# A change to a kernel

A Trainium2 kernel in Tile. Each change is traced through the code before it is run; then its result is given, and at the end why.

## The reference

~~~python
import math
import jax, jax.numpy as jnp
from jax import lax
import numpy as np
D_MODEL = 2048
BATCH = 1
SEQ = 256
DEPTH = 1
DEC_BATCH = 8
DEC_SEQ = 8
PAST_LEN = 2048
PAGE_SIZE = 128
RET_WIDTH = D_MODEL // 2
SGU_WIDTH = D_MODEL - RET_WIDTH
RET_HEADS = 8
RET_DK = RET_WIDTH // RET_HEADS
RET_DV = RET_WIDTH // RET_HEADS
SGU_GROUPS = 8
SGU_CH = SGU_WIDTH // SGU_GROUPS
CHUNK = 128
D_FF = 4 * D_MODEL
IN_WIDTH = 4 * RET_WIDTH + 2 * SGU_WIDTH
ROPE_THETA = 10000.0
EPS = 1e-6
kernel_name = "hybrid_retention_sgu_decoder_step"
def rmsnorm(x, g):
    xf = x.astype(jnp.float32)
    y = xf * lax.rsqrt(jnp.mean(xf * xf, axis=-1, keepdims=True) + EPS) * g.astype(jnp.float32)
    return y.astype(x.dtype)
def layernorm(x, g, b):
    xf = x.astype(jnp.float32)
    mu = jnp.mean(xf, axis=-1, keepdims=True)
    var = jnp.mean(jnp.square(xf - mu), axis=-1, keepdims=True)
    y = (xf - mu) * lax.rsqrt(var + EPS)
    if g is not None:
        y = y * g.astype(jnp.float32) + b.astype(jnp.float32)
    return y.astype(x.dtype)
def rotary(x, pos):
    d = x.shape[-1]
    inv = 1.0 / (ROPE_THETA ** (jnp.arange(0, d, 2, dtype=jnp.float32) / d))
    ang = pos.astype(jnp.float32)[:, None] * inv[None, :]
    cos = jnp.cos(ang)[None, :, None, :]
    sin = jnp.sin(ang)[None, :, None, :]
    xf = x.astype(jnp.float32)
    x1, x2 = xf[..., : d // 2], xf[..., d // 2:]
    return jnp.concatenate([x1 * cos - x2 * sin, x1 * sin + x2 * cos], axis=-1)
def retention(q, k, v, s0, clen):
    B, L, H, _ = q.shape
    n = L // clen
    def chunks(t):
        return t.astype(jnp.float32).reshape(B, n, clen, H, t.shape[-1]).transpose(1, 0, 3, 2, 4)
    qc, kc, vc = chunks(q), chunks(k), chunks(v)
    lg = jnp.log(1.0 - jnp.power(2.0, -5.0 - jnp.arange(H, dtype=jnp.float32)))
    idx = jnp.arange(clen, dtype=jnp.float32)
    diff = idx[:, None] - idx[None, :]
    dmask = jnp.where(diff[None] >= 0, jnp.exp(jnp.maximum(diff, 0.0)[None] * lg[:, None, None]), 0.0)
    cross = jnp.exp((idx + 1.0)[None, :] * lg[:, None])
    sdec = jnp.exp((clen - 1.0 - idx)[None, :] * lg[:, None])
    cdec = jnp.exp(clen * lg)
    def step(S, inp):
        qb, kb, vb = inp
        scores = jnp.einsum('bhnd,bhmd->bhnm', qb, kb) * dmask[None]
        o = jnp.einsum('bhnm,bhme->bhne', scores, vb) \
            + jnp.einsum('bhnd,bhde->bhne', qb, S) * cross[None, :, :, None]
        S_new = S * cdec[None, :, None, None] \
            + jnp.einsum('bhmd,bhme->bhde', kb * sdec[None, :, :, None], vb)
        return S_new, o
    S, o = lax.scan(step, s0.astype(jnp.float32), (qc, kc, vc))
    o = o.transpose(1, 0, 3, 2, 4).reshape(B, L, H, vc.shape[-1])
    return o, S
def spatial_gate(vn, w_s, b_s, clen):
    B, L, _ = vn.shape
    n = L // clen
    vr = vn.reshape(B, n, clen, SGU_GROUPS, SGU_CH)
    tri = jnp.tril(jnp.ones((clen, clen), dtype=w_s.dtype))
    w = w_s[:, :clen, :clen] * tri[None]
    s = jnp.einsum('gts,bnsgc->bntgc', w, vr) + b_s[:, :clen].T[None, None, :, :, None]
    return s.reshape(B, L, SGU_WIDTH)
def hybrid_layer(x, c, pos, s0, w_ada, b_ada, g_pre_mix, g_post_mix, g_pre_ffn, g_post_ffn,
                 w_in, w_s, b_s, ln_g, ln_b, w_o, w_ff1, w_ff2):
    B, L, _ = x.shape
    dt = x.dtype
    mod = (jax.nn.silu(c.astype(jnp.float32)) @ w_ada.astype(jnp.float32) + b_ada.astype(jnp.float32)).astype(dt)
    sh1, sc1, gt1, sh2, sc2, gt2 = jnp.split(mod[:, None, :], 6, axis=-1)
    h = rmsnorm(x, g_pre_mix) * (1 + sc1) + sh1
    z = h @ w_in
    q, k, v, g, u, vs = jnp.split(z, np.cumsum([RET_WIDTH] * 4 + [SGU_WIDTH])[:].tolist(), axis=-1)
    q = rotary(q.reshape(B, L, RET_HEADS, RET_DK), pos)
    k = rotary(k.reshape(B, L, RET_HEADS, RET_DK), pos) * (RET_DK ** -0.5)
    v = v.reshape(B, L, RET_HEADS, RET_DV)
    clen = min(CHUNK, L)
    o, S = retention(q, k, v, s0, clen)
    o = layernorm(o, None, None).astype(dt).reshape(B, L, RET_WIDTH)
    ret_out = jax.nn.silu(g) * o
    u = jax.nn.gelu(u)
    vn = layernorm(jax.nn.gelu(vs), ln_g, ln_b)
    sgu_out = u * spatial_gate(vn, w_s, b_s, clen)
    m = jnp.concatenate([ret_out, sgu_out], axis=-1) @ w_o
    x = x + gt1 * rmsnorm(m, g_post_mix)
    h2 = rmsnorm(x, g_pre_ffn) * (1 + sc2) + sh2
    f = jnp.square(jax.nn.relu(h2 @ w_ff1)) @ w_ff2
    x = x + gt2 * rmsnorm(f, g_post_ffn)
    return x, S, vn
def setup_inputs(seed: int = 0) -> dict:
    key = jax.random.key(seed)
    ks = jax.random.split(key, 24)
    f32 = jnp.float32
    nrm = lambda k, shape, s: jax.random.normal(k, shape, f32) * s
    return {
        "x_prompt": nrm(ks[0], (BATCH, SEQ, D_MODEL), 1.0),
        "x_sample": nrm(ks[1], (DEC_BATCH, DEC_SEQ, D_MODEL), 1.0),
        "state_ret": nrm(ks[2], (DEPTH, DEC_BATCH, RET_HEADS, RET_DK, RET_DV), 0.1),
        "c_prompt": nrm(ks[3], (BATCH, D_MODEL), 1.0),
        "c_sample": nrm(ks[4], (DEC_BATCH, D_MODEL), 1.0),
        "w_ada": nrm(ks[5], (DEPTH, D_MODEL, 6 * D_MODEL), D_MODEL ** -0.5),
        "b_ada": nrm(ks[6], (DEPTH, 6 * D_MODEL), 0.02),
        "g_pre_mix": 1.0 + nrm(ks[7], (DEPTH, D_MODEL), 0.02),
        "g_post_mix": 1.0 + nrm(ks[8], (DEPTH, D_MODEL), 0.02),
        "g_pre_ffn": 1.0 + nrm(ks[9], (DEPTH, D_MODEL), 0.02),
        "g_post_ffn": 1.0 + nrm(ks[10], (DEPTH, D_MODEL), 0.02),
        "w_in": nrm(ks[11], (DEPTH, D_MODEL, IN_WIDTH), D_MODEL ** -0.5),
        "w_s": nrm(ks[12], (DEPTH, SGU_GROUPS, CHUNK, CHUNK), 0.5 * CHUNK ** -0.5),
        "b_s": 1.0 + nrm(ks[13], (DEPTH, SGU_GROUPS, CHUNK), 0.02),
        "ln_g": 1.0 + nrm(ks[14], (DEPTH, SGU_WIDTH), 0.02),
        "ln_b": nrm(ks[15], (DEPTH, SGU_WIDTH), 0.02),
        "w_o": nrm(ks[16], (DEPTH, RET_WIDTH + SGU_WIDTH, D_MODEL), (RET_WIDTH + SGU_WIDTH) ** -0.5),
        "w_ff1": nrm(ks[17], (DEPTH, D_MODEL, D_FF), D_MODEL ** -0.5),
        "w_ff2": nrm(ks[18], (DEPTH, D_FF, D_MODEL), D_FF ** -0.5),
    }
def reference(x_prompt, x_sample, state_ret, c_prompt, c_sample, w_ada, b_ada, g_pre_mix,
              g_post_mix, g_pre_ffn, g_post_ffn, w_in, w_s, b_s, ln_g, ln_b, w_o, w_ff1, w_ff2):
    pos_prompt = jnp.arange(SEQ, dtype=jnp.int32)
    pos_sample = PAST_LEN + jnp.arange(DEC_SEQ, dtype=jnp.int32)
    yp, ys = x_prompt, x_sample
    sp_list, ss_list, vs_list = [], [], []
    for l in range(DEPTH):
        w = (w_ada[l], b_ada[l], g_pre_mix[l], g_post_mix[l], g_pre_ffn[l], g_post_ffn[l],
             w_in[l], w_s[l], b_s[l], ln_g[l], ln_b[l], w_o[l], w_ff1[l], w_ff2[l])
        s0_prompt = jnp.zeros((BATCH, RET_HEADS, RET_DK, RET_DV), jnp.float32)
        yp, sp, _ = hybrid_layer(yp, c_prompt, pos_prompt, s0_prompt, *w)
        ys, ss, vn_s = hybrid_layer(ys, c_sample, pos_sample, state_ret[l], *w)
        sp_list.append(sp)
        ss_list.append(ss)
        vs_list.append(vn_s)
    state_ret_prompt = jnp.stack(sp_list)
    state_ret_sample = jnp.stack(ss_list)
    sgu_v_sample = jnp.stack(vs_list)
    return (yp, ys, state_ret_prompt, state_ret_sample, sgu_v_sample)
_drawn_inputs = setup_inputs
def setup_inputs(seed=0):
    import zlib
    import numpy as np
    out = dict(_drawn_inputs(seed))
    spreads = {}
    factors = {'g_post_mix': 15.0,
     'g_pre_ffn': 54.34,
     'g_post_ffn': 81.103,
     'b_s': 61.833,
     'ln_g': 24.243,
     'ln_b': 23.996}
    for name, (base, spread) in spreads.items():
        noise = np.random.default_rng([zlib.crc32(name.encode()), seed]).standard_normal(out[name].shape)
        drawn = base * np.exp(spread * noise) if base else spread * noise
        out[name] = __import__('jax').numpy.asarray(drawn.astype(out[name].dtype))
    for name, factor in factors.items():
        out[name] = (out[name] * factor).astype(out[name].dtype)
    return out
~~~

## The kernel

This version passes the check below.

~~~python
import math
from contextlib import ExitStack
import numpy as np
import concourse.bass as bass
from concourse import mybir
from concourse._compat import with_exitstack
F32 = mybir.dt.float32
F32R = mybir.dt.float32r
AF = mybir.ActivationFunctionType
ALU = mybir.AluOpType
P = 128
D = 2048
KB = D // P
TP = 256
NB = 8
NS = 8
TS = NB * NS
T = TP + TS
H = 8
DK = 128
PAST = 2048
FF = 4 * D
NC_FF = 4
EPS = 1e-6
NSLOT = 104
NRAW = 4
NHALF = 3
EXTRA_LAST = 16
EXTRA_G = 1
EXTRA_O = 1
GATE_AT = 14
WL_POOL = 2
NPOOL = 4
NY_PE = 0
NY_G = 4
CHUNKS = [1, 1, 2, 4, 8]
N_ORDER = [40 + i for i in range(8)]
for _h in range(8):
    N_ORDER += [_h, 8 + _h, 16 + _h]
U_ORDER = [32 + i for i in range(8)]
U_EARLY = True
if U_EARLY:
    N_ORDER += U_ORDER
    G_ORDER = [24 + i for i in range(8)]
else:
    G_ORDER = U_ORDER + [24 + i for i in range(8)]
ZT = len(N_ORDER)
def _per_piece(ci):
    return 8 if ci == 0 else 16 // CHUNKS[ci]
def _w_in_pieces():
    out, k0 = [], 0
    for ci, kc in enumerate(CHUNKS):
        nt = _per_piece(ci)
        for q in range(0, ZT, nt):
            out.append((list(range(k0, k0 + kc)), N_ORDER[q : q + nt]))
        k0 += kc
    return out + [(list(range(KB)), [t]) for t in G_ORDER]
def _ada_groups():
    pre, k0 = [], 0
    for kc in CHUNKS:
        if kc == 1:
            pre.append([KB + k0, k0])
        else:
            pre += [[KB + k, KB + k + 1, k, k + 1] for k in range(k0, k0 + kc, 2)]
        k0 += kc
    gt1 = [[2 * KB + 4 * q + j for j in range(4)] for q in range(4)]
    ffn = [[4 * KB + k, 4 * KB + k + 1, 3 * KB + k, 3 * KB + k + 1] for k in range(0, KB, 2)]
    gt2 = [[5 * KB + 4 * q + j for j in range(4)] for q in range(4)]
    return pre, gt1, ffn, gt2
@with_exitstack
def hybrid_step(ctx: ExitStack, tc, A, O):
    nc = tc.nc
    slots = ctx.enter_context(tc.tile_pool(name="slots", bufs=NSLOT))
    wp = ctx.enter_context(tc.tile_pool(name="wp", bufs=2))
    cp = ctx.enter_context(tc.tile_pool(name="cp", bufs=1))
    tp = ctx.enter_context(tc.tile_pool(name="tp", bufs=4))
    ps_acc = ctx.enter_context(tc.tile_pool(name="ps_acc", bufs=4, space=bass.MemoryType.PSUM))
    ps_ada = ctx.enter_context(tc.tile_pool(name="ps_ada", bufs=1, space=bass.MemoryType.PSUM))
    ps_sm = ctx.enter_context(tc.tile_pool(name="ps_sm", bufs=3, space=bass.MemoryType.PSUM))
    uid = [0]
    def nm(s):
        uid[0] += 1
        return f"{s}_{uid[0]}"
    def slot(s="z", dt=F32, shape=(P, T)):
        return slots.tile(list(shape), dt, tag="slot", name=nm(s))
    def small(s="sm"):
        return ps_sm.tile([P, 512], F32, tag="sm", name=nm(s))
    V, S, G, PE = nc.vector, nc.scalar, nc.gpsimd, nc.tensor
    ROT, LNB = V, G
    def tt(out, a, b, op, eng=None):
        (eng or V).tensor_tensor(out=out, in0=a, in1=b, op=op)
    def sam(t):
        return t[:, TP:T].rearrange("p (b s) -> p b s", b=NB)
    def smod(m, f):
        return m[:, f, 1:9].unsqueeze(2).broadcast_to([P, NB, NS])
    eps = cp.tile([P, 1], F32, name="eps")
    V.memset(eps, EPS)
    cT = cp.tile([P, KB, 9], F32, name="cT")
    S.dma_start(cT, A["c"])
    csil = cp.tile([P, KB, 32], F32, name="csil")
    V.memset(csil, 0.0)
    S.activation(csil[:, :, 0:9], cT, AF.Silu)
    warm = cp.tile([P, 1], F32, name="warm")
    S.activation(warm, csil[:, 0, 0:1], AF.Abs_reciprocal_sqrt, bias=eps)
    vec = cp.tile([P, 160], F32, name="vec")
    S.dma_start(vec, A["vec"])
    cst = cp.tile([P, A["cst"].shape[1]], F32, name="cst")
    S.dma_start(cst, A["cst"])
    ident = cst[:, 0:128]
    ones = cst[:, 128:256]
    sel = cst[:, 384:416]
    sdec = cst[:, 272:288]
    crs = cst[:, 288:352].rearrange("p (h s) -> p h s", h=H)
    bm = cst[:, 352:384].rearrange("p (q b) -> p q b", q=4)
    bada = vec[:, 0:96]
    gvec = [vec[:, 96 + 16 * i : 112 + 16 * i] for i in range(4)]
    b1 = cp.tile([P, 96], F32, name="b1")
    V.tensor_scalar_add(b1, bada, 1.0)
    A1, SH1, G1, A2, SH2, G2 = [
        cp.tile([P, KB, 9], F32, name=n) for n in ("A1", "SH1", "G1", "A2", "SH2", "G2")
    ]
    mods = [SH1, A1, G1, SH2, A2, G2]
    def rsqrt_(out, var, n):
        y, a = [slot("rq") if n == T else tp.tile([P, n], F32, tag=f"rq{n}", name=nm("rq")) for _ in range(2)]
        S.activation(y, var, AF.Abs_reciprocal_sqrt, bias=eps)
        V.scalar_tensor_tensor(out=a, in0=y, scalar=-0.5, in1=y, op0=ALU.mult, op1=ALU.mult)
        V.scalar_tensor_tensor(out=a, in0=var, scalar=EPS, in1=a, op0=ALU.add, op1=ALU.mult)
        V.scalar_tensor_tensor(out=out, in0=a, scalar=1.5, in1=y, op0=ALU.add, op1=ALU.mult)
    def mean_part(pm, q, first, last):
        PE.matmul(pm[:, :T], ones, q, start=first, stop=last)
    def mean_rsqrt(parts, pm=None):
        if pm is None:
            pm = small("pm")
            for i, q in enumerate(parts):
                mean_part(pm, q, i == 0, i == len(parts) - 1)
        r = slot("r")
        rsqrt_(r, pm[:, :T], T)
        return r
    ada_piece = [0]
    def ada_group(feats):
        ncol = P * len(feats)
        nk = 2048 // ncol
        acc = None
        for pc in range(KB // nk):
            w = wp.tile([P, 2048], F32, tag="raw", bufs=NRAW, name=nm("adaw"))
            nc.sync.dma_start(w, A["w_ada"][ada_piece[0]])
            ada_piece[0] += 1
            if acc is None:
                acc = ps_ada.tile([P, 512], F32, tag="ada", name=nm("ada"))
            for k in range(nk):
                kb = pc * nk + k
                j = kb % 4
                PE.matmul(
                    acc[32 * j : 32 * j + 32, :ncol],
                    csil[:, kb, :],
                    w[:, k * ncol : (k + 1) * ncol],
                    start=kb < 4,
                    stop=kb >= KB - 4,
                    tile_position=(0, 32 * j),
                )
            if pc == KB // nk - 1:
                nf = len(feats)
                part = wp.tile([P, 512], F32, tag="part", name=nm("part"))
                V.transpose(part[:, :ncol], acc[:, :ncol])
                pv = part[:, :ncol].rearrange("p (i q r) -> p i q r", i=nf, q=4)
                pt = small("adaT")
                for q in range(4):
                    PE.matmul(pt[32 * q : 32 * q + 32, : 9 * nf], sel, pv[:, :, q, 0:9], start=True, stop=True, tile_position=(0, 32 * q))
                for i, f in enumerate(feats):
                    six, kb = f // KB, f % KB
                    src = pt[:, 9 * i : 9 * i + 9]
                    dst = mods[six][:, kb, :]
                    if six in (0, 3):
                        V.tensor_scalar(dst, src, bada[:, f : f + 1], None, op0=ALU.add)
                    else:
                        sc = (b1 if six in (1, 4) else bada)[:, f : f + 1]
                        gi = {1: 0, 2: 1, 4: 2, 5: 3}[six]
                        V.tensor_scalar(dst, src, sc, gvec[gi][:, kb : kb + 1], op0=ALU.add, op1=ALU.mult)
            yield
    def ada_seq(groups):
        for g in groups:
            yield from ada_group(g)
    def steps(it, n):
        for _ in range(n):
            next(it, None)
    def load_w(src, ncol=KB, eng=None):
        w = wp.tile([P, 2048], F32, tag="raw", bufs=NRAW, name=nm("raw"))
        nc.sync.dma_start(w[:, : P * ncol], src)
        blocks = []
        for c0 in range(0, ncol, 8):
            n = P * min(8, ncol - c0)
            wh = wp.tile([P, 1024], F32R, tag="wh", bufs=NHALF, name=nm("wh"))
            wl = wp.tile([P, 1024], F32R, tag="wl", bufs=NHALF, name=nm("wl"))
            r = w[:, P * c0 : P * c0 + n]
            S.copy(wh[:, :n], r)
            tt(wl[:, :n], r, wh[:, :n].bitcast(F32), ALU.subtract, eng)
            for i in range(0, n, P):
                blocks.append((wh[:, i : i + P], wl[:, i : i + P]))
        return blocks
    def mm3(acc, w, a, start, stop):
        wh, wl = w
        ah, al = a
        PE.matmul(acc[:, :T], wh, ah, start=start, stop=False)
        PE.matmul(acc[:, :T], wh, al, start=False, stop=False)
        PE.matmul(acc[:, :T], wl, ah, start=False, stop=stop)
    def new_acc():
        return ps_acc.tile([P, 512], F32, tag="acc", name=nm("acc"))
    def split(src, eng=None):
        hi, lo = slot("hi", F32R), slot("lo", F32R)
        S.copy(hi, src)
        tt(lo, src, hi.bitcast(F32), ALU.subtract, eng)
        return hi, lo
    def modulate(xt, r, Am, Sm, f, eng=None):
        t = slot("mt")
        V.scalar_tensor_tensor(out=t[:, :TP], in0=xt[:, :TP], scalar=Am[:, f, 0:1], in1=r[:, :TP], op0=ALU.mult, op1=ALU.mult)
        eng = eng or G
        tt(t[:, TP:], xt[:, TP:], r[:, TP:], ALU.mult, eng)
        tt(sam(t), sam(t), smod(Am, f), ALU.mult, eng)
        tt(sam(t), sam(t), smod(Sm, f), ALU.add, eng)
        hi, lo = slot("hi", F32R), slot("lo", F32R)
        S.activation(hi[:, :TP], t[:, :TP], AF.Identity, bias=Sm[:, f, 0:1])
        S.copy(hi[:, TP:], t[:, TP:])
        hb = hi.bitcast(F32)
        V.scalar_tensor_tensor(out=lo[:, :TP], in0=t[:, :TP], scalar=Sm[:, f, 0:1], in1=hb[:, :TP], op0=ALU.add, op1=ALU.subtract)
        tt(lo[:, TP:], t[:, TP:], hb[:, TP:], ALU.subtract)
        return hi, lo
    k0s = [sum(CHUNKS[:i]) for i in range(len(CHUNKS))]
    g_pre, g_gt1, g_ffn, g_gt2 = _ada_groups()
    ada_a, ada_b = ada_seq(g_pre), ada_seq(g_gt1 + g_ffn)
    ada_c = ada_seq(g_gt2)
    x = [slot("x") for _ in range(KB)]
    for i in range(KB):
        (G if i % 3 == 2 else nc.sync).dma_start(x[i], A["x"][i])
    sqx = []
    for i in range(KB):
        sq = slot("sq")
        if i % 2 == 0:
            S.activation(sq, x[i], AF.Square)
            sqx.append(sq)
        else:
            tt(sq, x[i], x[i], ALU.mult)
            tt(sqx[-1], sqx[-1], sq, ALU.add)
            if i % 4 == 3:
                tt(sqx[-2], sqx[-2], sqx[-1], ALU.add)
                sqx.pop()
    r1 = mean_rsqrt(sqx)
    steps(ada_a, 2 * CHUNKS[0])
    gateT = [None] * 8
    rope = {}
    sg = {}
    def sgu_loads():
        def ld(n, cols, src, rows=P):
            t = slot(n)
            nc.sync.dma_start(t[:rows, :cols], src)
            return t
        sg["lng"] = [ld("lng", 256, A["ln_g"][j].partition_broadcast(P)) for j in range(4)]
        sg["lnb"] = [ld("lnb", 256, A["ln_b"][j].partition_broadcast(P)) for j in range(4)]
        sg["tri"] = ld("tri", 192, A["tri"])
        sg["ws"] = [ld("ws", 256, A["w_s"][j]) for j in range(4)]
        sg["wss"] = [ld("wss", 256, A["w_ss"][j], TS) for j in range(2)]
        sg["bs"] = [ld("bs", 256, A["b_s"][j].partition_broadcast(P)) for j in range(4)]
        for n in ("cos", "sin"):
            rope[n] = ld(n, T, A[n])
    def sgu(vs):
        lng, lnb, tri = sg["lng"], sg["lnb"], sg["tri"]
        for j in range(4):
            w = sg["ws"][j][:, :256].rearrange("p (g t) -> p g t", g=2)
            tt(w, w, tri[:, :P].unsqueeze(1).broadcast_to([P, 2, P]), ALU.mult, G)
        for j in range(2):
            w = sg["wss"][j][:TS, :256].rearrange("p (g t) -> p g t", g=4)
            tt(w, w, tri[:TS, P : P + TS].unsqueeze(1).broadcast_to([TS, 4, TS]), ALU.mult, G)
        for j in range(8):
            S.activation(vs[j], vs[j], AF.Gelu_apprx_tanh)
        rows = [P, P, TS]
        gv = [[slot("gv") for _ in range(4)] for _ in range(3)]
        st = [tp.tile([P, 4, 6], F32, tag="st", name=nm("st")) for _ in range(3)]
        mv = cp.tile([P, 3, 2], F32, name="sgu_mv")
        V.memset(mv, 1.0)
        rs = cp.tile([P, 3], F32, name="sgu_rs")
        for t in range(3):
            n = rows[t]
            for j in range(4):
                pt = small("gvT")
                for e in range(2):
                    PE.transpose(pt[:n, P * e : P * (e + 1)], vs[2 * j + e][:, P * t : P * t + n], ident)
                S.copy(gv[t][j][:n, :256], pt[:n, :256])
                V.bn_stats(st[t][:n, j, :], gv[t][j][:n, :256])
            V.bn_aggr(mv[:n, t, :], st[t][:n])
        rsqrt_(rs, mv[:, :, 1], 3)
        for t in (2, 0, 1):
            n = rows[t]
            for j in range(4):
                g = gv[t][j][:n, :256]
                V.tensor_scalar(g, g, mv[:n, t, 0:1], rs[:n, t : t + 1], op0=ALU.subtract, op1=ALU.mult)
                tt(g, g, lng[j][:n, :256], ALU.mult, G)
                tt(g, g, lnb[j][:n, :256], ALU.add, LNB)
                if t == 2:
                    nc.sync.dma_start(O["v"][j], g)
        sg["gv"] = gv
    def sgu_gate():
        gv = sg.pop("gv")
        for j in range(4):
            ws, wss, bs = sg["ws"][j], sg["wss"][j // 2], sg["bs"][j]
            for e in range(2):
                pg = small("gate")
                cs = slice(P * e, P * (e + 1))
                for t in range(2):
                    PE.matmul(pg[:, P * t : P * (t + 1)], gv[t][j][:, cs], ws[:, cs], start=True, stop=True)
                PE.matmul(pg[:, TP:T], gv[2][j][:TS, cs], wss[:TS, TS * (2 * (j % 2) + e) : TS * (2 * (j % 2) + e + 1)], start=True, stop=True)
                gt = slot("gate")
                tt(gt[:, :TP].rearrange("p (c t) -> p c t", c=2), pg[:, :TP].rearrange("p (c t) -> p c t", c=2),
                   bs[:, cs].unsqueeze(1).broadcast_to([P, 2, P]), ALU.add)
                tt(sam(gt), pg[:, TP:T].rearrange("p (b s) -> p b s", b=NB),
                   bs[:, P * e : P * e + NS].unsqueeze(1).broadcast_to([P, NB, NS]), ALU.add)
                gateT[2 * j + e] = gt
    def rot(q):
        sw = slot("sw")
        S.copy(sw[0:64, :], q[64:128, :])
        S.copy(sw[64:128, :], q[0:64, :])
        tt(q, q, rope["cos"], ALU.mult)
        tt(sw, sw, rope["sin"], ALU.mult, ROT)
        tt(q, q, sw, ALU.add)
    oT = [None] * 8
    q_pad = [cp.tile([P, 272], F32, name=f"q_pad{i}") for i in range(2)]
    s_pad = [cp.tile([P, P], F32, name=f"s_pad{i}") for i in range(2)]
    for t in q_pad + s_pad:
        G.memset(t, 0.0)
    def ijs(a):
        return a.rearrange("p (i j s) -> p i j s", i=2, j=4)
    def rows_ijs(a):
        return a.rearrange("p (j c) -> p j c", j=4)[:, :, 0:16].rearrange("p j (i s) -> p i j s", i=2)
    def ret_pair(qkv, pr, o, mv):
        kts, vts = slot("kts"), slot("vts")
        os_ = slot("os")
        s0s, qs = [], []
        for e in range(2):
            h = 2 * pr + e
            q, k, v = qkv[e]
            rot(q)
            rot(k)
            s0 = [slot("s0") for _ in range(4)]
            for i in range(4):
                nc.sync.dma_start(s0[i][:, :256], A["s0"][h, i])
            dm = slot("dm")
            nc.sync.dma_start(dm, A["dmask"][h])
            rw = slice(64 * e, 64 * e + 64)
            c0 = TP if e == 0 else TP - 64
            nr = 64 if e == 0 else 128
            pv = small("pv")
            for t in range(2):
                PE.transpose(pv[:, P * t : P * (t + 1)], v[:, P * t : P * (t + 1)], ident)
            PE.transpose(pv[:nr, 256:384], v[:, c0:T], ident)
            vt = slot("vt")
            V.tensor_copy(vt[:, :256], pv[:, :256])
            V.tensor_copy(vts[rw, :128], pv[rw, 256:384])
            pk = small("pk")
            for t in range(2):
                PE.transpose(pk[:, P * t : P * (t + 1)], k[:, P * t : P * (t + 1)], ident)
            PE.transpose(pk[:nr, 256:384], k[:, c0:T], ident)
            kt = slot("kt")
            for t in range(2):
                S.activation(kt[:, P * t : P * (t + 1)], pk[:, P * t : P * (t + 1)], AF.Copy, scale=sdec[:, 2 * h + t : 2 * h + t + 1])
            S.copy(kts[rw, :128], pk[rw, 256:384])
            sc = small("sc")
            PE.matmul(sc[:, 0:256], k[:, 0:128], q[:, 0:256], start=True, stop=True)
            PE.matmul(sc[:, 256:384], k[:, 128:256], q[:, 128:256], start=True, stop=True)
            PE.matmul(sc[:nr, 384:448], k[:, c0:T], q[:, TP:T], start=True, stop=True)
            sT, sT1, sp = slot("sT"), slot("sT1"), s_pad[pr % 2]
            tt(sT[:, :256], sc[:, :256], dm[:, :256], ALU.mult)
            tt(sT1[:, :128], sc[:, 256:384], dm[:, :128], ALU.mult)
            tt(rows_ijs(sp[rw, :]), ijs(sc[rw, 384:448]), ijs(dm[rw, TP:T]), ALU.mult)
            qp = q_pad[e]
            tt(qp[:].rearrange("p (i r) -> p i r", i=2)[:, :, 0:128].rearrange("p i (j c) -> p i j c", j=4)[:, :, :, 0:8],
               ijs(q[:, TP:T]), crs[:, h, :].unsqueeze(1).unsqueeze(1).broadcast_to([P, 2, 4, NS]), ALU.mult)
            po = small("po")
            PE.matmul(po[:, 0:128], sT[:, 0:128], vt[:, 0:128], start=True, stop=True)
            PE.matmul(po[:, 128:256], sT[:, 128:256], vt[:, 0:128], start=True, stop=False)
            PE.matmul(po[:, 128:256], sT1[:, 0:128], vt[:, 128:256], start=False, stop=True)
            PE.matmul(po[:, 256:384], sp[rw, :], vts[rw, :128], start=True, stop=False)
            for i in range(2):
                for j in range(4):
                    b = 4 * i + j
                    PE.matmul(po[32 * j : 32 * j + 32, 256:384], qp[:, 128 * i + 32 * j : 128 * i + 32 * j + 32],
                              s0[b // 2][:, P * (b % 2) : P * (b % 2) + P], start=False, stop=i == 1, tile_position=(0, 32 * j))
            later.append((h, kt, vt))
            o[h] = slot("o")
            S.copy(o[h][:, :256], po[:, :256])
            S.copy(os_[:, P * e : P * (e + 1)], po[:, 256:384])
            s6 = tp.tile([P, 3, 6], F32, tag="st6", name=nm("st6"))
            m_ = mv[:, h % 4]
            for t in range(2):
                V.bn_stats(s6[:, t, :], o[h][:, P * t : P * (t + 1)])
                V.bn_aggr(m_[:, t, :], s6[:, t, :])
            V.bn_stats(s6[:, 2, :], os_[:, P * e : P * (e + 1)])
            V.bn_aggr(m_[:, 2, :], s6[:, 2, :])
            s0s.append(s0)
        for i in range(4):
            ve = slot("ve")
            tt(ve[:, :256].rearrange("p (b e) -> p b e", b=2), vts[:, :128].unsqueeze(1).broadcast_to([P, 2, P]),
               bm[:, pr, 2 * i : 2 * i + 2].unsqueeze(2).broadcast_to([P, 2, P]), ALU.mult, G)
            pns = [small("pn") for _ in range(2)]
            for e in range(2):
                rw = slice(64 * e, 64 * e + 64)
                PE.matmul(pns[e][:, :256], kts[rw, :128], ve[rw, :256], start=True, stop=True)
            for e in range(2):
                h = 2 * pr + e
                g8 = float((1.0 - 2.0 ** (-5.0 - h)) ** NS)
                sb = s0s[e][i][:, :256]
                V.scalar_tensor_tensor(out=sb, in0=sb, scalar=g8, in1=pns[e][:, :256], op0=ALU.mult, op1=ALU.add)
                nc.sync.dma_start(O["ss"][h, i], sb)
        return os_
    later = []
    def prompt_state():
        h, kt, vt = later.pop(0)
        pp = small("pp")
        for t in range(2):
            PE.matmul(pp[:, :P], kt[:, P * t : P * (t + 1)], vt[:, P * t : P * (t + 1)], start=t == 0, stop=t == 1)
        st = slot("stp")
        S.copy(st[:, :P], pp[:, :P])
        nc.sync.dma_start(O["sp"][h], st[:, :P])
    def ret_norm(hs, o, oss, mv):
        rs = tp.tile([P, 12], F32, tag="rs12", name=nm("rs12"))
        rsqrt_(rs, mv[:].rearrange("p h t c -> p (h t) c")[:, :, 1], 12)
        for h in hs:
            os_ = oss[(h % 4) // 2]
            pt = small("oT")
            for t in range(3):
                src = o[h][:, P * t : P * (t + 1)] if t < 2 else os_[:, P * (h % 2) : P * (h % 2) + P]
                i = 3 * (h % 4) + t
                V.tensor_scalar(src, src, mv[:, h % 4, t, 0:1], rs[:, i : i + 1], op0=ALU.subtract, op1=ALU.mult)
                PE.transpose(pt[:, P * t : P * (t + 1)], src, ident)
            ot = slot("oT")
            S.copy(ot[:, :TP], pt[:, :TP])
            V.tensor_copy(ijs(ot[:, TP:]), rows_ijs(pt[:, 256:384]))
            oT[h] = ot
    z = {}
    hx = []
    pend = {"o": {}, "oss": [], "mv": None}
    mix = [None] * KB
    def mix_u(j, src):
        a = slot("act")
        S.activation(a, src, AF.Gelu_apprx_tanh)
        tt(a, a, gateT[j], ALU.mult)
        mix[8 + j] = split(a)
    def mix_g(j, src):
        a = slot("act")
        S.activation(a, src, AF.Silu)
        tt(a, a, oT[j], ALU.mult)
        mix[j] = split(a)
    def after_tile(ti):
        if ti == 7:
            sgu([z.pop(t) for t in N_ORDER[:8]])
        elif ti == GATE_AT:
            sgu_gate()
        elif ti >= 32:
            mix_u(ti - 32, z.pop(N_ORDER[ti]))
        elif ti > 7 and (ti - 8) % 6 == 5:
            pr = (ti - 8) // 6
            qkv = [[z.pop(c * 8 + 2 * pr + e) for c in range(3)] for e in range(2)]
            if pr % 2 == 0:
                pend["o"], pend["oss"] = {}, []
                pend["mv"] = tp.tile([P, 4, 3, 2], F32, tag="mv", bufs=2, name=nm("mv"))
            pend["oss"].append(ret_pair(qkv, pr, pend["o"], pend["mv"]))
            if pr % 2 == 1:
                ret_norm([2 * pr - 2, 2 * pr - 1, 2 * pr, 2 * pr + 1], pend["o"], pend["oss"], pend["mv"])
    pieces = _w_in_pieces()
    offs = [0]
    for ks, ts_ in pieces:
        offs.append(offs[-1] + P * P * len(ks) * len(ts_))
    def w_in_piece(i):
        ks, ts_ = pieces[i]
        n = len(ks) * len(ts_)
        return load_w(A["w_in"][offs[i] : offs[i + 1]].rearrange("(p c) -> p c", p=P), n, G if i < WL_POOL else V)
    piece = 0
    for ci, kc in enumerate(CHUNKS):
        k0 = k0s[ci]
        last = ci == len(CHUNKS) - 1
        for k in range(k0, k0 + kc):
            hx.append(modulate(x[k], r1, A1, SH1, k, V if ci == 0 else G))
        if last:
            sgu_loads()
        nt = _per_piece(ci)
        npc = -(-ZT // nt)
        extra = 2 * CHUNKS[ci + 1] if not last else EXTRA_LAST
        done = 0
        for g in range(npc):
            w = w_in_piece(piece)
            piece += 1
            want = extra * (g + 1) // npc
            steps(ada_b if last else ada_a, want - done)
            done = want
            for t in range(min(nt, ZT - g * nt)):
                ti = g * nt + t
                f = N_ORDER[ti]
                acc = new_acc()
                for k in range(kc):
                    mm3(acc, w[t * kc + k], hx[k0 + k], k == 0, k == kc - 1)
                if ci == 0:
                    z[f] = slot("z")
                    if ti % 3 == 2:
                        V.tensor_copy(z[f], acc[:, :T])
                    else:
                        S.copy(z[f], acc[:, :T])
                elif kc <= 2 and ti % 2 == 0:
                    tmp = slot("zt")
                    S.copy(tmp, acc[:, :T])
                    tt(z[f], z[f], tmp, ALU.add, G)
                else:
                    tt(z[f], z[f], acc[:, :T], ALU.add)
                if last:
                    after_tile(ti)
    for gi, f in enumerate(G_ORDER):
        w = w_in_piece(piece)
        piece += 1
        steps(ada_b, EXTRA_G)
        acc = new_acc()
        for k in range(KB):
            mm3(acc, w[k], hx[k], k == 0, k == KB - 1)
        (mix_u if f >= 32 else mix_g)(f % 8, acc[:, :T])
    def project(name, base, n, act, order, first4, extra, done, w0=None):
        m = 0
        while m < n:
            if m == 0 and first4:
                accs = [new_acc() for _ in range(4)]
                for pc in range(4):
                    w = w0 if w0 and pc == 0 else load_w(A[name][base + pc])
                    extra()
                    for kk in range(4):
                        k = order[4 * pc + kk]
                        for i in range(4):
                            mm3(accs[i], w[4 * kk + i], act[k], pc == 0 and kk == 0, pc == 3 and kk == 3)
                for i in range(4):
                    done(i, accs[i])
                m = 4
                continue
            w = load_w(A[name][base + m])
            extra()
            acc = new_acc()
            for i in range(KB):
                k = order[i]
                mm3(acc, w[k], act[k], i == 0, i == KB - 1)
            done(m, acc)
            m += 1
    xs = [None] * KB
    gm = [None] * KB
    sums = {}
    def add_sq(key, src, final):
        sq = slot("sq")
        S.activation(sq, src, AF.Square)
        if key not in sums:
            sums[key] = [sq]
        elif final:
            sums[key].append(sq)
        else:
            tt(sums[key][0], sums[key][0], sq, ALU.add, G)
    def scale_by(src, Gm, f):
        t = slot("gm")
        V.tensor_scalar(t[:, :TP], src[:, :TP], Gm[:, f, 0:1], None, op0=ALU.mult)
        tt(sam(t), src[:, TP:T].rearrange("p (b s) -> p b s", b=NB), smod(Gm, f), ALU.mult)
        return t
    def done_o(m, acc):
        add_sq("m", acc[:, :T], m == KB - 1)
        gm[m] = scale_by(acc, G1, m)
        xs[m] = slot("x")
        nc.sync.dma_start(xs[m], A["x"][m])
    ks_o = list(range(8, 16)) + list(range(8))
    nat = list(range(KB))
    project("w_o", 0, KB, mix, ks_o, True, lambda: steps(ada_b, EXTRA_O), done_o)
    w0 = load_w(A["w_ff1"][0])
    rm = mean_rsqrt(sums["m"])
    x1 = xs
    pm1 = small("pm")
    for f in list(range(KB - NPOOL, KB)) + list(range(KB - NPOOL)):
        e = V if f < KB - NPOOL else G
        tt(gm[f], gm[f], rm, ALU.mult, e)
        tt(xs[f], xs[f], gm[f], ALU.add, e)
        if e is G:
            tt(gm[f], x1[f], x1[f], ALU.mult, G)
        else:
            S.activation(gm[f], x1[f], AF.Square)
            if f % 4 == 3:
                steps(ada_b, 1)
            if f % 3 == 2:
                for _ in range(2):
                    prompt_state()
    for f in range(KB):
        mean_part(pm1, gm[f], f == 0, f == KB - 1)
    r2 = mean_rsqrt(None, pm1)
    steps(ada_b, 100)
    h2 = [modulate(x1[f], r2, A2, SH2, f) for f in range(KB)]
    facc = [None] * KB
    for c in range(NC_FF):
        act = [None] * KB
        def done_1(m, acc):
            rl, a = slot("rl"), slot("a")
            S.activation(rl, acc[:, :T], AF.Relu)
            tt(a, rl, rl, ALU.mult, G)
            act[m] = split(a)
        project("w_ff1", 16 * c, KB, h2, nat, c == 0, lambda: steps(ada_c, 1) if c < 2 else None, done_1, w0 if c == 0 else None)
        def done_2(m, acc):
            if c == 0:
                facc[m] = slot("f")
                S.copy(facc[m], acc[:, :T])
                return
            tt(facc[m], facc[m], acc[:, :T], ALU.add)
            if c == NC_FF - 1:
                add_sq("f", facc[m], m == KB - 1)
                facc[m] = scale_by(facc[m], G2, m)
        project("w_ff2", 16 * c, KB, act, nat, False, lambda: None, done_2)
    rf = mean_rsqrt(sums["f"])
    sums_pe = {}
    for f in range(NY_PE):
        sums_pe[f] = new_acc() if f < 4 else small("y")
        PE.matmul(sums_pe[f][:, :T], ident, x1[f], start=True, stop=False)
    for f in list(range(KB - NY_G, KB)) + list(range(KB - NY_G)):
        e = G if f >= KB - NY_G else V
        tt(facc[f], facc[f], rf, ALU.mult, e)
        if f in sums_pe:
            PE.matmul(sums_pe[f][:, :T], ident, facc[f], start=False, stop=True)
            S.copy(x1[f], sums_pe[f][:, :T])
            nc.sync.dma_start(O["y"][f], x1[f])
        else:
            tt(facc[f], facc[f], x1[f], ALU.add, e)
            (S if f % 2 else nc.sync).dma_start(O["y"][f], facc[f])
def _consts():
    f4 = np.float32
    inv = f4(1.0) / (10000.0 ** (np.arange(0, DK, 2) / DK)).astype(f4)
    pos = np.concatenate([np.arange(TP), np.tile(PAST + np.arange(NS), NB)]).astype(f4)
    ang = (inv[:, None] * pos[None, :]).astype(f4)
    cos = np.concatenate([np.cos(ang)] * 2, 0).astype(f4)
    sin = np.concatenate([-np.sin(ang), np.sin(ang)], 0).astype(f4)
    gam = 1.0 - 2.0 ** (-5.0 - np.arange(H, dtype=np.float64))
    sc = DK ** -0.5
    dm = np.zeros((H, P, T))
    m, n = np.arange(P)[:, None], np.arange(TP)[None, :]
    sb, ss = np.divmod(np.arange(TS), NS)
    same = (sb[:, None] == sb[None, :]) & (ss[None, :] >= ss[:, None])
    for h in range(H):
        dm[h, :, :TP] = np.where(n >= m, gam[h] ** np.maximum(n - m, 0), 0.0) * sc
        blk = np.where(same, gam[h] ** np.maximum(ss[None, :] - ss[:, None], 0), 0.0) * sc
        dm[h, :TS, TP:] = blk
        dm[h, TS:, TP:] = blk
    cst = np.zeros((P, 416))
    cst[:, 0:128] = np.eye(P)
    cst[:, 128:256] = 1.0 / D
    cst[:, 384:416] = np.tile(np.eye(32), (4, 1))
    for h in range(H):
        for t in range(2):
            cst[:, 272 + 2 * h + t] = gam[h] ** (TP - 1 - (P * t + np.arange(P))) * sc
        cst[:, 288 + 8 * h : 296 + 8 * h] = gam[h] ** (np.arange(NS) + 1.0)
    for pr in range(4):
        for b in range(NB):
            for e in range(2):
                col = np.where(sb == b, gam[2 * pr + e] ** (NS - 1.0 - ss), 0.0) * sc
                cst[64 * e : 64 * e + 64, 352 + 8 * pr + b] = col
    tri = np.zeros((P, 192))
    tri[:, :P] = np.arange(P)[None, :] >= np.arange(P)[:, None]
    tri[:TS, P:] = same
    return {"cos": cos, "sin": sin, "dmask": dm.astype(f4), "cst": cst.astype(f4), "tri": tri.astype(f4)}
def _layout(i):
    g = {k: np.asarray(v) for k, v in i.items()}
    f = np.ascontiguousarray
    r = _consts()
    x = np.concatenate([g["x_prompt"].reshape(TP, D), g["x_sample"].reshape(TS, D)], 0)
    r["x"] = f(x.T).reshape(KB, P, T)
    c = np.concatenate([g["c_prompt"].reshape(1, D), g["c_sample"].reshape(NB, D)], 0)
    r["c"] = f(c.T.reshape(KB, P, 9).transpose(1, 0, 2))
    vecs = [g["b_ada"], g["g_pre_mix"], g["g_post_mix"], g["g_pre_ffn"], g["g_post_ffn"]]
    r["vec"] = f(np.concatenate([v.reshape(-1, P) for v in vecs], 0).T)
    r["ln_g"] = f(g["ln_g"].reshape(4, 256))
    r["ln_b"] = f(g["ln_b"].reshape(4, 256))
    ws = g["w_s"][0]
    r["w_s"] = f(ws.transpose(2, 0, 1).reshape(P, 4, 256).transpose(1, 0, 2))
    wss = np.tile(ws[:, :NS, :NS].transpose(2, 0, 1), (NB, 1, NB))
    r["w_ss"] = f(wss.reshape(TS, 2, 256).transpose(1, 0, 2))
    r["b_s"] = f(g["b_s"].reshape(4, 256))
    s0 = g["state_ret"][0].reshape(4, 2, H, DK, DK)
    r["s0"] = f(s0.transpose(2, 0, 3, 1, 4).reshape(H, 4, P, 256))
    wa = g["w_ada"][0].reshape(KB, P, 96, P)
    out = []
    for gr in sum(_ada_groups(), []):
        nk = 16 // len(gr)
        blk = wa[:, :, gr, :].reshape(KB // nk, nk, P, len(gr) * P)
        out.append(blk.transpose(0, 2, 1, 3).reshape(KB // nk, P, 2048))
    r["w_ada"] = f(np.concatenate(out, 0))
    wi = g["w_in"][0].reshape(KB, P, 48, P)
    out = []
    for ks, ts_ in _w_in_pieces():
        out.append(wi[ks][:, :, ts_, :].transpose(1, 2, 0, 3).reshape(-1))
    r["w_in"] = f(np.concatenate(out, 0))
    def full(w, order, first4):
        k, n = w.shape
        w4 = w.reshape(KB, P, n // P, P)
        out = w4.transpose(2, 1, 0, 3).reshape(n // P, P, 2048).copy()
        if first4:
            for pc in range(4):
                ks = order[4 * pc : 4 * pc + 4]
                out[pc] = w4[ks][:, :, :4, :].transpose(1, 0, 2, 3).reshape(P, 2048)
        return out
    nat = list(range(KB))
    r["w_o"] = f(full(g["w_o"][0], list(range(8, 16)) + list(range(8)), True))
    r["w_ff1"] = f(full(g["w_ff1"][0], nat, True))
    w2 = g["w_ff2"][0]
    r["w_ff2"] = f(np.concatenate([full(w2[D * c : D * (c + 1)], nat, False) for c in range(NC_FF)], 0))
    return r
_OUTS = {
    "y": (KB, P, T),
    "sp": (H, P, P),
    "ss": (H, 4, P, 256),
    "v": (4, TS, 256),
}
def kernel(**inputs):
    import concourse.bacc as _bacc
    import concourse.tile as _tile
    from concourse.bass_utils import run_bass_kernel_spmd as _run
    nc = _bacc.Bacc("TRN2", target_bir_lowering=False, num_devices=1)
    arrays, A, O = {}, {}, {}
    for name, a in _layout(inputs).items():
        arrays[f"in_{name}_dram"] = a
        A[name] = nc.dram_tensor(f"in_{name}_dram", a.shape, mybir.dt.from_np(a.dtype), kind="ExternalInput").ap()
    for name, shape in _OUTS.items():
        O[name] = nc.dram_tensor(f"out_{name}_dram", shape, F32, kind="ExternalOutput").ap()
    with _tile.TileContext(nc) as tc:
        hybrid_step(tc, A, O)
    r = _run(nc, [arrays], core_ids=[0])
    o = {k: np.asarray(r.results[0][f"out_{k}_dram"]) for k in _OUTS}
    y = o["y"].reshape(D, T).T
    yp = np.ascontiguousarray(y[:TP]).reshape(1, TP, D)
    ys = np.ascontiguousarray(y[TP:]).reshape(NB, NS, D)
    sp = o["sp"].reshape(1, 1, H, DK, DK)
    ss = o["ss"].reshape(H, 4, P, 2, P).transpose(1, 3, 0, 2, 4).reshape(1, NB, H, DK, DK)
    v = o["v"].transpose(1, 0, 2).reshape(1, NB, NS, 1024)
    return yp, ys, np.ascontiguousarray(sp), np.ascontiguousarray(ss), np.ascontiguousarray(v)
~~~

## The check

Each version is built for the chip and then run in the instruction-level simulator with its race detector on. The run must end, and the outputs must be finite and agree with the reference within bounds. A version can fail by a data race, a semaphore race, a deadlock, NaN or inf, wrong values, a read of memory that it has not written, or a refusal by the build. The simulator fills memory that was never written with NaN and refuses most reads of bytes that still belong to an earlier tile. Tile gives a tile its slot at its first write; tiles of one tag take their slots in the order in which the code first writes them, while other ready work may be reordered; a deadlock over slots is found when the kernel is built.

## Change 1, to the kernel above

~~~diff
--- before.py
+++ after.py
@@ -28,8 +28,8 @@
 EXTRA_LAST = 16
 EXTRA_G = 1
 EXTRA_O = 1
-GATE_AT = 14
-WL_POOL = 2
+GATE_AT = 17
+WL_POOL = 3
 NPOOL = 4
 NY_PE = 0
 NY_G = 4
@@ -583,6 +583,8 @@
             if f % 3 == 2:
                 for _ in range(2):
                     prompt_state()
+    while later:
+        prompt_state()
     for f in range(KB):
         mean_part(pm1, gm[f], f == 0, f == KB - 1)
     r2 = mean_rsqrt(None, pm1)
~~~

### Trace

1. The diff, hunk by hunk.
 - `GATE_AT` 14 → 17 moves `sgu_gate()`. It touches the slots `gv`, `ws`, `wss`, `bs`, the eight new `gate` slots and the PSUM tag `sm`.
 - `WL_POOL` 2 → 3 makes w_in piece 2 take `G` in `load_w`. It touches `raw`, `wh` and `wl`.
 - `while later: prompt_state()` is added after the `x1` loop. It touches `kt`, `vt`, `sm`, a `stp` slot and `O["sp"]`.

2. Does 17 hide another branch of `after_tile`? The chain is `ti == 7`, `ti == GATE_AT`, `ti >= 32`, then `(ti - 8) % 6 == 5`. The last branch fires at ti = 13, 19, 25, 31. For 17 the remainder is 3, so no `ret_pair` is swallowed, and at 14 (remainder 0) nothing else was due. All four pairs still run, and `ZT` = 8 + 24 + 8 = 40 puts the u tiles at 32..39.

3. Is `gateT` filled before its first reader? `mix_u` reads `gateT[j]` from ti = 32 in program order. `sgu_gate` at 17 assigns all eight entries, and `sg["gv"]` was set by `sgu` at ti = 7. The single `sg.pop("gv")` still has its key. Python therefore sees real tiles, and Tile tracks the reads after the writes.

4. Do the longer lives of `gv` (12), `ws` (4), `wss` (2), `bs` (4) overflow 104 slots? Between the end of ti = 14 and ti = 17 the last chunk has kc = 8, so the branch is `tt(z[f], z[f], acc[:, :T], ALU.add)`, which takes no slot. `load_w` draws on `wp`, and `ada_group` on `wp`, `ps_ada` and `sm`. The sequence of slot first writes is thus identical: pair 0, eight gates, pair 1.

5. A count at pair 0, e = 1, just when `sT1` is written.
 - z: 32 − 3 − 1 = 28.
 - hx: 32.
 - gv, ws, wss, bs and rope: 24.
 - kts, vts, os: 3.
 - s0: 8.
 - kt and vt of two heads: 4.
 - o of the first head: 1.
 - dm, sT, sT1: 3.

 The sum is 103, within 104, and this point precedes ti = 14 in both versions. At the gate itself: 26 + 32 + 24 + 4 + 2 + 1 = 89, plus 8 is 97. Pair 1 at ti = 19 comes after the gate, so it finds the 22 gate operands already released; a gate later than 19 would not give that.

6. PSUM `sm` has three buffers. Moving the gate does not change its place among `adaT` tiles. Each `pg` is written by three matmuls with `start=True, stop=True` over disjoint columns and read by the two `tt` adds. Each `pt` in `ada_group` is read in the same generator step. No `sm` tile is held open across ti = 14..17, so three buffers rotate. The adds stay on `V`, which may read PSUM; one PSUM operand each.

7. Does piece 2 on GpSimd meet an illegal operand? Chunk 0 has `_per_piece(0)` = 8, hence five pieces 0..4, each 8 blocks of one k. Piece 2 has n = 8, one `wh`/`wl` block [128, 1024]. The subtract reads `raw` and `wh.bitcast(F32)` and writes `wl`, all SBUF; the Trainium skill bars GpSimd from PSUM, and none of the three is in PSUM. Pieces 0 and 1 have the same shapes and dtypes, and the subtraction is the same fp32 one, so the low part keeps its value.

8. Is the wl rotation at risk? `NHALF` = 3: pieces 0, 1, 2 take the three buffers, and piece 3 waits for piece 0's matmuls. Those depend on `hx[0]`, whose sample part uses `V` for ci == 0, and on earlier work only. Piece 2's reads of `wh` follow the ScalarE copy through a Tile semaphore, and PE waits on the G write likewise. No wait points forward in program order.

9. Does the added loop run? The loop over f takes 12..15 on G, then 0..11 on V. In the V branch f % 3 == 2 at 2, 5, 8, 11, two pops each: eight pops. `later` received one append per head, eight in all. It is empty, so `while later` emits nothing, and no extra `sm` buffer competes with `pm1`.

10. Weighing: no fault was met. The riskiest change is the longer hold on the gate operands, closed by the fact that no slot is first written between ti = 14 and 17 and that the gate precedes the pair at 19. The new GpSimd subtract repeats the form of pieces 0 and 1, with its order kept by Tile. The forecast is a pass.

Verdict before the run: it passes the check (chance of passing: 96 in 100).

### Result

The version passed the check.

## Why change 1 passed

A near version produced NaN or inf:

~~~text
output 0 (1, 256, 2048): relative error 1.857e-06 (under 2e-2 is asked for); farthest at (0, 108, 1964): 372.5699768066406 for 372.5712890625
output 1 (8, 8, 2048): relative error 1.440e-06 (under 2e-2 is asked for); farthest at (3, 6, 804): -2.278003692626953 for -2.278759002685547
output 2 (1, 1, 8, 128, 128): relative error nan (under 2e-2 is asked for); farthest at (0, 0, 6, 0, 0): nan for 1.595679521560669; 32768 of 131072 elements are not finite
output 3 (1, 8, 8, 128, 128): relative error 7.997e-07 (under 2e-2 is asked for); farthest at (0, 4, 2, 106, 13): 3.8888912200927734 for 3.888895034790039
[cut]
~~~

From that version to this one:

~~~diff
--- before.py
+++ after.py
@@ -31,5 +31,5 @@
 GATE_AT = 17
 WL_POOL = 3
-NPOOL = 5
+NPOOL = 4
 NY_PE = 0
 NY_G = 4
@@ -584,4 +584,6 @@
                 for _ in range(2):
                     prompt_state()
+    while later:
+        prompt_state()
     for f in range(KB):
         mean_part(pm1, gm[f], f == 0, f == KB - 1)
~~~

The easiest place to break was the store of the prompt states. `ret_pair` appends one entry to `later` per head, eight in all, and each `prompt_state()` pops the oldest and writes one `O["sp"][h]`.

The pops sit in the V branch under `if f % 3 == 2:`, two at a time, so `NPOOL` decides how many run. With `NPOOL = 4` the V branch covers f = 0 to 11 and hits 2, 5, 8 and 11: eight pops, and `while later:` finds nothing left.

With the near version's `NPOOL = 5` the V branch ends at f = 10, giving 2, 5 and 8: six pops and no drain. Heads 6 and 7 are never stored. The message fits exactly: the farthest element is given as (0, 0, 6, 0, 0), which lies in head 6, and 32768 equals 2 × 128 × 128. The other outputs shown are finite and close.

Either differing hunk alone restores eight stores by count; each alone is not run. The deciding rule comes from the code's counts plus the checker's NaN fill of unwritten memory.

The later gate holds because `GATE_AT = 17` is a tile at which no `ret_pair` is due, and it still comes before pair 1 at 19 and before `mix_u` at 32.

On a chip. No chip run of this version is shown, and a pass in the simulator leaves that open.

The trace in hindsight. The forecast was right. Step 9 decided it: four hits at f = 2, 5, 8, 11, two pops each, against eight appends. Steps 2 to 5 closed the gate move; 97 of 104 slots holds as a bound at the gate, and the 22 released gate operands recount correctly. Step 5's 103 is one too high: the last read of head 1's `k` is the third `sc` matmul, before `sT1` is written, so `z` counts 27 and the sum is 102, and the conclusion stands. Steps 7 and 8 closed the GpSimd subtract, with five pieces of eight blocks. The pass settles the doubts over slots and the `wl` rotation, since a deadlock over slots is found when the kernel is built. No step rested on left-out lines.

To carry over. When a constant that splits a loop between engines also gates side work in one branch, count the queue's pops against its appends for the new value, and check whether a drain follows.
